# A change to a kernel

A Trainium2 kernel in raw Bass. Each change is traced through the code before it is run; then its result is given, and at the end why.

## The inputs

From the reference program:

~~~python
D_MODEL = 2048
BATCH = 1
SEQ = 256
DEPTH = 1
CONV_CH = 1024
CONV_K = 31
N_HEADS = 8
QK_NOPE = 128
QK_ROPE = 64
V_HEAD = 128
QK_HEAD = QK_NOPE + QK_ROPE
Q_LORA = 768
KV_LORA = 512
ATTN_CH = N_HEADS * V_HEAD
MIX_WIDTH = CONV_CH + ATTN_CH
IN_COLS = 2 * CONV_CH + Q_LORA + KV_LORA + QK_ROPE
ROPE_THETA = 10000.0
Q_BLOCK = 128
D_FF = ((8 * D_MODEL // 3 + 255) // 256) * 256
EPS = 1e-6
POOL_WIDTH = D_MODEL // 2
POOL_WINDOWS = (2, 4, 8, 16)
POOL_GROUP = POOL_WIDTH // len(POOL_WINDOWS)
LRU_WIDTH = D_MODEL // 2
LRU_HEADS = 8
LRU_HEAD_DIM = LRU_WIDTH // LRU_HEADS
CONV_WIDTH = 4
LRU_C = 8.0
MIX_WIDTH_2 = POOL_WIDTH + LRU_WIDTH
IN_PROJ_WIDTH = POOL_WIDTH + 2 * LRU_WIDTH
PEER_HEADS = 8
PEER_N_KEYS = 128
PEER_N_EXPERTS = PEER_N_KEYS * PEER_N_KEYS
PEER_D_KEY = 256
PEER_HALF = PEER_D_KEY // 2
PEER_TOPK = 16
PEER_CHUNK = 128
_drawn_inputs = setup_inputs
def setup_inputs(seed=0):
    out = dict(first_inputs(seed))
    for name, value in second_inputs(seed + 1).items():
        if name != "x":
            out[name + "_2"] = value
    return out
def setup_inputs(seed=0):
    import zlib
    import numpy as np
    out = dict(_drawn_inputs(seed))
    spreads = {}
    factors = {'conv_ln_b': 3.154,
     'norm1_g_2': 3.928,
     'pool_b_2': 7.617,
     'pool_scale_2': 18.987,
     'conv_b_2': 12.506,
     'gate_a_b_2': 64.0,
     'gate_x_b_2': 50.406,
     'norm2_g_2': 30.272,
     'norm_f_g_2': 7.851}
    for name, (base, spread) in spreads.items():
        noise = np.random.default_rng([zlib.crc32(name.encode()), seed]).standard_normal(out[name].shape)
        drawn = base * np.exp(spread * noise) if base else spread * noise
        out[name] = __import__('jax').numpy.asarray(drawn.astype(out[name].dtype))
    for name, factor in factors.items():
        out[name] = (out[name] * factor).astype(out[name].dtype)
    return out
~~~

## The kernel

This version passes the check below. Parts that the changes do not touch are left out, as marked.

~~~python
from contextlib import ExitStack
import numpy as np
import concourse.bass as bass
from concourse import mybir
ALU = mybir.AluOpType
ACT = mybir.ActivationFunctionType
AX = mybir.AxisListType
F32 = mybir.dt.float32
F32R = mybir.dt.float32r
I32 = mybir.dt.int32
U32 = mybir.dt.uint32
P = 128
S = 256
TT = S // P
D = 2048
DT = D // P
# ... lines 17 to 34 left out
PH = 8
NKEY = 128
TOPK = 16
HSLOTS = TT * TOPK
SLOTS = PH * HSLOTS
NEG = -3.0e38
HROWS = PH * TOPK
DENSE = 1024
GATHERED = D - DENSE
EARLY = 100
ADDED_ROWS = 114
PRODUCTS = TT * HROWS
def row_order():
    products = [("u", t, n, k) for t in range(TT) for n in range(PH) for k in range(TOPK)]
    sums = [("v", t, n, k) for t in range(TT) for n in range(PH) for k in range(TOPK)]
    order, taken, first = [], 0, 2 * TOPK
    for j, what in enumerate(products):
        order.append(what)
        if (j + 1 - first) * EARLY >= (taken + 1) * (PRODUCTS - first):
            order.append(sums[taken])
            taken += 1
# ... lines 56 to 62 stand in the diff
SCATTERED = ROW_AT["u", 1, 0, 8]
LATER = PRODUCTS + EARLY
ADDED_END = PRODUCTS + ADDED_ROWS
SUMMED_ROWS = PRODUCTS - ADDED_ROWS
ROWS_AT = {0: range(2), 2: range(2, 4), 8: range(4, 6), 20: range(6, 7), 24: range(7, 9), 31: range(9, 11), 37: range(11, 13),
           43: range(13, 17), SCATTERED: range(17, 18), LATER: range(18, 23)}
ROWS_LEFT = {SCATTERED: (4, 5, 6, 7, 8, 11, 12, 13, 14), LATER: range(18)}
ROWS_FREE = {2: 1, 8: 2, 20: 4, 24: 5, 31: 6, 37: 7, 43: PH}
ROWS_ALL = 23
ROWS_FROM = {}
ROWS_SIGNAL = [*range(18), *ROWS_LEFT[SCATTERED][0:5]]
def row_buffers():
    before, uses, count, plan = {}, {}, {}, []
    ring, base = [], 0
    for j, what in enumerate(ROW_ORDER):
        if j in ROWS_AT:
            turn = (j - base) % len(ring) if ring else 0
            kept = [b for b in [*ring[turn:], *ring[:turn]] if b not in ROWS_LEFT.get(j, ())]
            ring, base = [*ROWS_AT[j], *kept], j
        b = ring[(j - base) % len(ring)]
        signal = ROWS_SIGNAL[b]
        uses[signal] = uses.get(signal, 0) + 1
        user = row_user(*what)
        count[user] = count.get(user, 0) + 1
        plan.append((b, uses[signal], count[user], before.get(b, before.get(ROWS_FROM.get(b)))))
# ... lines 88 to 93 stand in the diff
    return min(SUMMED_ROWS, (m + 1) * SUMMED_ROWS // (NKEY - 6))
GROUP = 4
GROUPS = P // GROUP
TURNED = TOPK * (PH + 1)
def group_after(u, first):
    g, rest = divmod(u - first, 3)
    return g if rest == 0 and 0 <= g < GROUPS else None
RING = 4
TILE_HOMES = RING + 1
HIGHS = 3
UNIT = 2048
KU = 8
CG = 256
HCH = 16
CHUNKS = [(c, min(HCH, FT - c)) for c in range(0, FT, HCH)]
def unit_plan():
    seq = [("in1", 26, True), ("kraw", 1, False), ("ukv", HEADS // 2, False), ("uq", HEADS, False), ("out1", 16, True)]
    for j, (_, n) in enumerate(CHUNKS):
# ... lines 112 to 116 left out
    for name, n, split in seq:
        unit[name], piece[name], plain[name] = len(free), n_piece, n_plain
        for _ in range(n):
            loads.append({"uq": 4}.get(name, 1) + (loads[-RING] if len(loads) >= RING else 0))
            if split:
# ... lines 122 to 131 left out
NI = {name: n for n, (name, _) in enumerate(NORMS)}
WIDE = ("post", "ffn", "postf", "n1", "n2")
ADDED = ("post", "postf", "n2")
# ... lines 135 to 147 left out
    at, col = {}, 0
# ... lines 149 to 153 left out
def build(nc, A, out):
    PC, NPARAM = param_columns()
    with ExitStack() as ctx:
# ... lines 157 to 160 left out
        at = base
        for name, words in (("raw", RING * UNIT), ("whi", 4 * 1024), ("wlo", 4 * 1024), ("xhi", DT * S), ("xlo", DT * S),
                            ("res", DT * S), ("tmp", DT * S), ("mix", DT * S), ("arena", 10240), ("rest", 4736), ("spare", 960)):
            place[name] = at
            at += words * 4
        def sb(name, region, start, shape, dt=F32):
            return nc.alloc_sbuf_tensor_at(name, shape, dt, offset=place[region] + 4 * start)
# ... lines 168 to 176 left out
        def keep(name, shape, dt=F32):
# ... lines 178 to 185 left out
        small = keep("small", [P, 64])
        halfpi = keep("halfpi", [P, 1])
        expert = keep("expert", [P, SLOTS], I32)
        dots = keep("dots", [P, SLOTS])
# ... lines 190 to 205 left out
        conv_a = sb("conv_a", "arena", 0, [P, CT, S])
        conv_u = sb("conv_u", "arena", 2048, [P, CT, CPAD + S])
        q_lat = sb("q_lat", "arena", 4336, [P, QLT, S])
        kv_lat = sb("kv_lat", "arena", 5872, [P, KVT, S])
        k_raw = sb("k_raw", "arena", 6896, [P, S])
        sig = sb("sig", "arena", 7152, [P, 2, 2, S])
        sq_ln = sb("sq_ln", "arena", 2048, [P, CT, S])
        rot = sb("rot", "arena", 7152, [P, HEADS // 2, S])
        mean_b = sb("mean_b", "arena", 8176, [P, S])
        angle = sb("angle", "arena", 8432, [P, S])
        cosT = sb("cosT", "arena", 8688, [P, S])
        sinT = sb("sinT", "arena", 8944, [P, S])
        k_pe = sb("k_pe", "arena", 9200, [P, S])
# ... lines 219 to 221 left out
        v_tok = sb("v_tok", "xlo", 2048, [P, TT, HEADS * VH])
        h_split = sb("h_split", "arena", 0, [P, HCH, 2, S], F32R)
        hhi, hlo = h_split[:, :, 0, :], h_split[:, :, 1, :]
        silu = sb("silu", "arena", 2 * HCH * S, [P, 2, S])
        hid = sb("hid", "arena", 2 * HCH * S + 2 * S, [P, 2, S])
        LPAD = LCONV - 1
        p_u = sb("p_u", "arena", 0, [P, 8, WMAX + S])
        l_x = sb("l_x", "arena", 2176, [P, 8, LPAD + S])
        l_i = sb("l_i", "arena", 2176, [P, 8, S])
        l_gelu = sb("l_gelu", "arena", 4248, [P, 8, S])
        l_xc = sb("l_xc", "arena", 6296, [P, 8, S])
        win = sb("win", "arena", 8344, [P, WMAX + S])
        win2 = sb("win2", "arena", 8616, [P, WMAX + S])
        edge = sb("edge", "arena", 8888, [P, len(POOL_WINDOWS), WMAX])
        p_d = tmp[:, 0:8, :]
        l_m = tmp[:, 8:16, :]
# ... lines 238 to 243 stand in the diff
        homes = [("res", 0), ("res", D), ("tmp", D), ("arena", 2 * D), ("arena", 4 * D), ring[0]]
        homes += [("whi", 0), ("whi", D), ("wlo", 0), ("xlo", 0), ("xlo", D), ("wlo", D), ring[1]]
        homes += [ring[2], ring[3], ("mix", 0), ("mix", D), ("tmp", 0)]
        row = [sb(f"row{n}", region, start, [P, D]) for n, (region, start) in enumerate(homes)]
        homes = [*(("xhi", m * GATHERED) for m in range(4)), ("arena", 3 * D)]
        row += [sb(f"row{len(row) + n}", region, start, [P, GATHERED]) for n, (region, start) in enumerate(homes)]
        choice = sb("choice", "rest", choice_at, [P, TT, 2, HROWS])
        turned = sb("turned", "rest", turned_at, [P, 3, P])
        hot_homes = [("arena", 4 * D), ("arena", 4 * D + 2 * GROUP * NKEY), ("rest", sq_r_at)]
        hot_a = [sb(f"hot_a{m}", region, start, [P, GROUP, NKEY]) for m, (region, start) in enumerate(hot_homes)]
        hot_b = [sb(f"hot_b{m}", region, start + GROUP * NKEY, [P, GROUP, NKEY]) for m, (region, start) in enumerate(hot_homes)]
        HOTS = len(hot_homes)
        spread_all = sb("spread_all", "raw", 0, [P, TT, 5 * 16 * S])
        spread = [spread_all[:, t, 0:NKEY * P].rearrange("p (i c) -> p i c", i=NKEY) for t in range(TT)]
        tile_homes = [("arena", 2 * D), ("arena", 3 * D + DENSE), ("arena", 4 * D), ("arena", 4 * D + DENSE),
                      ("rest", choice_at)]
        high_homes = [("arena", 2 * D + DENSE), ("rest", choice_at + DENSE), ("rest", choice_at + 2 * DENSE)]
        v_tile = [sb(f"v_tile{m}", region, start, [P, DENSE]) for m, (region, start) in enumerate(tile_homes)]
        v_lo = [sb(f"v_lo{m}", region, start, [P, DENSE], F32R) for m, (region, start) in enumerate(tile_homes)]
        v_hi = [sb(f"v_hi{m}", region, start, [P, DENSE], F32R) for m, (region, start) in enumerate(high_homes)]
        spread_hi = sb("spread_hi", "spare", 0, [P, HIGHS, TT, P], F32R)
        low_homes = [("rest", 0), ("rest", TT * P), ("rest", choice_at + 3 * DENSE)]
        spread_lo = [sb(f"spread_lo{m}", region, start, [P, TT, P], F32R) for m, (region, start) in enumerate(low_homes)]
        gain_row = sb("gain_row", "raw", 2 * D, [P, D])
        gain_all = sb("gain_all", "raw", 3 * D, [P, D])
        scrap = sb("scrap", "raw", 0, [P, TT, D])
        diag = sb("diag", "rest", sq_sum_at, [P, 4, P])
        wq_homes = [("tmp", D), ("arena", 2 * D), ("arena", 4 * D), *ring, ("whi", 0), ("whi", D), ("wlo", 0)]
        wq_homes += [("xlo", 0), ("xlo", D), ("wlo", D), *ring[1:]]
        wq = [sb(f"wq{m}", region, start, [P, KU, 2, P]) for m, (region, start) in enumerate(wq_homes)]
        qh = sq_r
        sc = [sb(f"sc{t}", "xhi", t * 2 * PH * NKEY, [P, PH, 2, NKEY]) for t in range(TT)]
        work = sb("work", "spare", 0, [P, 2, NKEY])
# ... lines 277 to 286 left out
        pg_all = ctx.enter_context(nc.psum_tensor("pg", [P, 2048], F32))
        pl = [pl_all[:, n * 512:(n + 1) * 512] for n in range(4)]
        pg = [pg_all[:, n * 512:(n + 1) * 512] for n in range(4)]
        def parts(pair):
            v = pl_all[:, pair * 1024:(pair + 1) * 1024].rearrange("p (f h s) -> p f h s", f=2, h=2)
            return v[:, :, 0, :], v[:, :, 1, :]
        z_tok = pg_all
# ... lines 294 to 312 left out
        sq_added = sem("sq_added")
# ... lines 314 to 371 left out
        lam_exp = sem("lam_exp")
# ... lines 373 to 384 left out
        wq_in += [s for s in [sem(f"wq_in{n}") for n in range(1, PH)] for _ in range(2)]
# ... lines 386 to 397 left out
        row_signal = [sem(f"row_full{n}") for n in range(18)]
        row_full = [row_signal[ROWS_SIGNAL[n]] for n in range(ROWS_ALL)]
        dot_done = sem("dot_done")
        row_added = sem("row_added")
        row_summed = sem("row_summed")
        turned_done = sem("turned_done")
        turned_ready = sem("turned_ready")
        hot_ready = sem("hot_ready")
        hot_used = sem("hot_used")
        spread_ready = sem("spread_ready")
        tile_full = [*slot_full, x_in[0]]
        tile_hi, tile_lo = w_hi, w_lo
        spread_high, spread_low = x_hi, x_lo
        tile_used = sem("tile_used")
        dense_done = sem("dense_done")
# ... lines 413 to 419 stand in the diff
        fin_sq = sem("fin_sq")
        fin_inv = sem("fin_inv")
        fin_rstd = sem("fin_rstd")
        fin_out = sem("fin_out")
        stored = sem("stored")
        dve_step = sem("dve_step")
        const_step = sem("const_step")
        first_ready = const_step
        FIRST_READY = 4
        def landed(unit):
            return 16 * LOADS[unit]
        def tile_landed(m):
# ... lines 432 to 434 left out
        def sq_count(n, t4):
            return sum(8 if m in WIDE else -(-k // 4) for m, k in NORMS[:n]) + t4 + 1
        def tiles_before(n):
            return sum(k for m, k in NORMS[:n] if m not in LATE)
# ... lines 439 to 456 left out
        def _(sp):
            for c in range(4):
                sp.dma_start(res[:, 4 * c:4 * c + 4, :], A["x"][:, 4 * c:4 * c + 4, :]).then_inc(x_in[c], 16)
            sp.dma_start(par[:], A["par"]).then_inc(par_in, 16)
            def slot_free(unit, i=None, step=0):
                if unit < RING:
                    return
                split, count = FREE[unit - RING]
                s = w_lo if split else plain_used
                if i is None:
                    sp.wait_ge(s, count)
                else:
                    sp.wait_ge(s, i * step + (count - step))
            def split_unit(unit, src, k=KU):
                dst = raw[:, unit % RING, 0:k * CG].rearrange("p (k c) -> p k c", k=k)
                sp.dma_start(dst, src).then_inc(slot_full[unit % RING], 16)
# ... lines 473 to 478 left out
            def groups(unit, n, parts, halves_first=False):
# ... lines 480 to 484 left out
                with sp.Fori(1, n) as i:
                    for j, (w, cols, step, k0, k) in enumerate(parts):
# ... lines 487 to 491 left out
            for u in range(UNIT0["kraw"] + 1):
                slot_free(u)
                sp.dma_start(raw[:, u % RING, :], A["w_in"][u]).then_inc(slot_full[u % RING], 16)
                if u == 3:
                    sp.dma_start(angle[:].bitcast(I32), A["positions"].broadcast_to([P, S])).then_inc(pos_in, 16)
            for n in range(HEADS // 2):
# ... lines 498 to 500 left out
                sp.dma_start(plain(u, KVT, c), block_of(A["w_ukv"], 0, KVT, n * c, c)).then_inc(slot_full[u % RING], 16)
            for m in range(HEADS):
# ... lines 503 to 505 left out
                for a in range(2):
                    for at, c, m in ((a * NOPE, 0, NOPE), (2 * NOPE + a * ROPE, NOPE, ROPE)):
                        src = block_of(A["w_uq"], half * QLT // 2, QLT // 2, (2 * n + a) * QK + c, m)
                        sp.dma_start(w[:, :, at:at + m], src).then_inc(slot_full[u % RING], 16)
            groups(UNIT0["out1"], 4, [(A["w_out"], j * CG, 2 * CG, 0, KU) for j in range(2)], True)
            for j, (t0, n) in enumerate(CHUNKS):
# ... lines 512 to 519 left out
            for n, w in enumerate(("gate_a_w_2", "gate_x_w_2")):
                u = UNIT0["gates"] + n
                slot_free(u)
                sp.dma_start(plain(u, 8, P), A[w][0].rearrange("h p c -> p h c")).then_inc(slot_full[u % RING], 16)
            for n in range(8, 12):
                if n == 11:
                    u = UNIT0["pool"]
                    slot_free(u)
                    sp.dma_start(plain(u, 4, 2, 2 * P), A["pool_w_2"][0].rearrange("g (k p) c -> p g k c", p=P))\
                        .then_inc(slot_full[u % RING], 16)
                group(in2_unit(n), A["w_in_2"], IN2_COLS[n])
            groups(UNIT0["out2"], 4, [(A["w_out_2"], j * CG, 2 * CG, 0, KU) for j in range(2)])
            sp.wait_ge(lru_y, 8)
            sp.dma_start(gain_d[:], A["norm2_g_2"].broadcast_to([P, D])).then_inc(zgain_in, 16)
            sp.wait_ge(pool_done, 4)
            sp.dma_start(keysT[:], A["peer_keys_2"]).then_inc(keys_in, 16)
            for m in range(15):
                if 3 <= m < 7:
                    slot_free(W0 + m - 3)
                elif m == 7:
                    sp.wait_ge(piece_used, PIECE0["out2"] + 32)
                elif m >= 13:
# ... lines 542 to 548 stand in the diff
                    sp.wait_ge(hot_used, TT * GROUPS)
                    sp.wait_ge(row_added, ADDED_ROWS)
                elif m >= TILE_HOMES:
                    sp.wait_ge(tile_used, m - TILE_HOMES + 1)
                if m == GAIN_AT:
                    sp.dma_start(gain_row[0:1, :], A["norm_f_g_2"].rearrange("(a n) -> a n", a=1)).then_inc(gain_in, 16)
                sp.dma_start(v_tile[m % TILE_HOMES][:], A["peer_v_dense"][m]).then_inc(tile_full[m % TILE_HOMES], 16)
            for t in range(TT):
                for q in range(4):
                    sp.wait_ge(fin_out, 4 * t + q + 1)
                    sp.dma_start(out[0, t * P:(t + 1) * P, q * 512:(q + 1) * 512], acc[:, t, q * 512:(q + 1) * 512])\
                        .then_inc(stored, 16)
            sp.wait_ge(stored, 4 * 16 * TT)
        @block.gpsimd
        def _(pool):
# ... lines 564 to 593 left out
            for m, name in enumerate(ADDED):
                sq = {"post": mix, "postf": mix}.get(name)
                n = sq_count(NI[name], -1)
                if m:
                    pool.wait_ge(norm_sum, NI[ADDED[m - 1]] + 1)
                pool.wait_ge(norm_sq, n + 2)
                a, b = (sq_r[:, 0], sq_r[:, 1]) if sq is None else (sq[:, 0:2, :], sq[:, 2:4, :])
                nc.gpsimd.tensor_tensor(sq_sum[:], a, b, ALU.add).then_inc(sq_added, 1)
                pool.wait_ge(sq_added, 6 * m + 1)
                with pool.Fori(1, 3) as i:
                    for j in range(2):
                        pool.wait_ge(norm_sq, i * 2 + (n + j + 1))
                        pool.sem_inc(pool_step, 1)
                        a = sq_r[:, j] if sq is None else two_tiles(sq, j, i)
                        nc.gpsimd.tensor_tensor(sq_sum[:], sq_sum[:], a, ALU.add).then_inc(sq_added, 1)
                        pool.wait_ge(sq_added, i * 2 + (6 * m + j))
                        pool.sem_inc(pool_step, 1)
                pool.wait_ge(norm_sq, n + 7)
# ... lines 612 to 617 stand in the diff
                    pool.wait_ge(sel_first, 1)
                elif (table == "u" and k == 0) or j == 8:
                    pool.wait_ge(sel_ready, t * PH + n + 1)
                if j == 0:
                    pool.wait_ge(tok_r, 8)
                if j in ROWS_FREE:
# ... lines 624 to 634 stand in the diff
            def norm_total(n, sq, t0=0, t1=None):
                tiles = NORMS[n][1]
                if n:
                    pe.wait_ge(norm_inv, n)
                for t in range(t0, t1 or tiles):
                    if t % 4 == 0:
                        pe.wait_ge(norm_sq, sq_count(n, t // 4))
                    last = mm(pnorm, ones[:], sq[:, t, :], start=(t == 0), stop=(t == tiles - 1))
                if (t1 or tiles) == tiles:
                    last.then_inc(norm_sum, 1)
            def wide_total(name):
                n = NI[name]
                pe.wait_ge(norm_inv, n)
                pe.wait_ge(sq_added, 6 * (ADDED.index(name) + 1))
# ... lines 649 to 720 left out
            def layer(piece, turns, ready, done=0, first=0, **k):
                with pe.Fori(first, turns) as i:
                    for j in range(2):
                        pe.wait_ge(ready, i * 2 + (done + j + 1))
# ... lines 725 to 749 left out
            def keys_values(n):
# ... lines 751 to 758 left out
                for tt in range(TT):
# ... lines 760 to 833 left out
            def pair(n, between):
# ... lines 835 to 857 left out
            pair(0, between_0)
            pair(1, between_1)
            pair(2, between_2)
            pair(3, between_3)
# ... lines 862 to 867 left out
            for c, (t0, n) in enumerate(CHUNKS):
# ... lines 869 to 933 left out
            def queries(n, halves=(0, 1), tokens=range(TT), done=wq_used):
                bank, cols, width = pl[n % 2], tokens[0] * P, len(tokens) * P
                for half in halves:
# ... lines 937 to 946 left out
                    if half == 1:
                        last.then_inc(done, 1)
            def peer_scores(n, tokens=range(TT)):
# ... lines 950 to 955 left out
                for t in tokens:
                    for half in range(2):
                        m = 2 * t + half
                        last = mm(pl[2 + n % 2][:, m * P:(m + 1) * P], qh[:, n % 2, half, t * P:(t + 1) * P],
                                  keysT[:, half * PH + n, :], start=True, stop=True)
# ... lines 961 to 981 left out
            for t in range(TT):
# ... lines 983 to 991 left out
            for n in range(2, PH):
# ... lines 993 to 995 left out
            peer_scores(PH - 1)
            def add_row(t, n, k):
                b, use, at, _ = ROW_PLAN[ROW_AT["v", t, n, k]]
                pe.wait_ge(diag_ready, at)
                pe.wait_ge(row_full[b], 16 * use)
                for c, width in ((1024, 512), (1536, 512)):
                    last = mm(pl_all[:, c:c + width], diag[:, (at - 1) % 4, :], row[b][:, c - DENSE:c - DENSE + width],
                              start=at == 1, stop=at == ADDED_ROWS, skip_group_check=True)
                last.then_inc(row_added, 1)
            def turn(t):
                pe.wait_ge(weight_ready, PH // 2 * (t + 1))
                if t:
                    pe.wait_ge(spread_ready, GROUPS)
                for m, src in enumerate((choice[:, t, 0, :], choice[:, t, 1, :], dots[:, t * HROWS:(t + 1) * HROWS])):
                    last = nc.tensor.transpose(pl[0][:, m * P:(m + 1) * P], src, ident[:])
                last.then_inc(turned_done, 1)
            def spread_group(t, g):
# ... lines 1013 to 1021 left out
                for c in range(GROUP):
                    last = mm(bank[:, c * NKEY:(c + 1) * NKEY], a[:, c, :], b[:, c, :], start=True, stop=True)
                last.then_inc(hot_used, 1)
            def dense(m):
                def part(weights, columns, first, final):
                    for t in range(TT):
                        for h in range(2):
                            last = mm(pg[2 * t + h], weights(t), columns[:, h * 512:(h + 1) * 512], start=(first and m == 0),
                                      stop=(final and m == NKEY - 1), skip_group_check=True)
# ... lines 1031 to 1047 left out
            pe.wait_ge(sc_ready, 2 * PH)
            u = 0
            for table, t, n, k in ROW_ORDER[:LATER]:
                if table == "v":
                    add_row(t, n, k)
                    continue
# ... lines 1054 to 1061 left out
            for g in range(GROUPS):
                spread_group(1, g)
                if (g + 1) * added // GROUPS > g * added // GROUPS:
                    add_row(*ROW_ORDER[LATER + g * added // GROUPS][1:])
            pe.wait_ge(spread_ready, TT * GROUPS)
            for m in range(NKEY):
# ... lines 1068 to 1070 left out
            pe.wait_ge(tile_used, NKEY)
            pe.sem_inc(dense_done, 1)
        @block.scalar
        def _(act):
            activation = nc.scalar.activation
            def copy(o, i):
                return nc.scalar.activation(o, i, ACT.Copy)
# ... lines 1078 to 1091 left out
            def weights_hi(unit, piece, k=KU, i=None, step=0, halves=(0, 1), after=None, parts=(0, 1)):
                for half in halves:
# ... lines 1094 to 1096 left out
                    for f in parts:
                        n = piece + 2 * half + f
                        if after:
                            act.wait_ge(hi_used, after)
                        elif n >= 4:
                            act.wait_ge(piece_used, n - 3 if i is None else i * step + (n - 3))
                        copy(whi[:, n % 4, 0:k, :], w[:, :, f, :]).then_inc(w_hi, 1)
            def input_hi(ready, gain, unit, piece, after):
                def square(t):
                    activation(tmp[:, t:t + 2, :], res[:, t:t + 2, :], ACT.Square).then_inc(norm_sq, 1)
                for t in range(0, DT, 2):
                    if t >= 12:
                        weights_hi(unit, piece, halves=(0,), after=after, parts=(t // 2 - 6,))
                    act.wait_ge(ready, t // 2 + 1)
                    activation(xhi[:, t, :], res[:, t, :], ACT.Copy, scale=col(gain, t))
                    activation(xhi[:, t + 1, :], res[:, t + 1, :], ACT.Copy, scale=col(gain, t + 1)).then_inc(x_hi, 1)
                    if t < 12:
                        square(t)
                weights_hi(unit, piece, halves=(1,), after=after, parts=(0,))
                square(12)
                square(14)
                weights_hi(unit, piece, halves=(1,), after=after, parts=(1,))
# ... lines 1119 to 1122 left out
            for f in range(8, DT):
                activation(mix[:, f, :], res[:, f, :], ACT.Copy, scale=col("pre_mix_norm", f)).then_inc(x_gain, 1)
            weights_hi(UNIT0["in1"], PIECE0["in1"], halves=(0,), parts=(0,))
            norm_root(NI["x"])
            for t in range(0, DT, 2):
                act.wait_ge(norm_out, t + 2)
                copy(xhi[:, t:t + 2, :], mix[:, t:t + 2, :]).then_inc(x_hi, 1)
# ... lines 1130 to 1132 left out
            def in1_out(g):
                act.wait_ge(piece_used, PIECE0["in1"] + 4 * (g + 1))
                a, b = PAIRS[g % 2]
                if g < 8:
                    j = g // 2
                    if g % 2 == 0:
                        dst, fn = conv_a[:, 2 * j:2 * j + 2, :], ACT.Copy
# ... lines 1140 to 1143 left out
                else:
                    j = g - 8
                    dst, fn = (kv_lat[:, 2 * j:2 * j + 2, :] if j < 2 else q_lat[:, 2 * j - 4:2 * j - 2, :]), ACT.Copy
# ... lines 1147 to 1149 left out
            for g in range(1, len(IN1_COLS)):
                weights_hi(UNIT0["in1"] + 2 * g, PIECE0["in1"] + 4 * g)
                in1_out(g - 1)
                if g == 2:
                    act.wait_ge(freq_done, 1)
                    copy(small[:, 32:33], pg[0][:, 0:1]).then_inc(freq_read, 1)
# ... lines 1156 to 1168 left out
            copy(k_raw[:], pl[2][:, 0:S]).then_inc(in1_ready, 1)
            norm_root(NI["q"])
            for n in range(HEADS // 2):
                act.wait_ge(plain_used, PLAIN0["ukv"] + n + 1)
                copy(k_nope[:, 2 * n:2 * n + 2, :], two(pl[n])).then_inc(kv_ready, 1)
                if n % 2:
                    for a in range(2):
                        copy(v_tok[:, a, n // 2 * 512:(n // 2 + 1) * 512], pg[a][:]).then_inc(kv_ready, 1)
            def queries_out(n):
                act.wait_ge(qpe_done, n + 1)
                copy(q_pe[:, n, :], pg[0][:, 0:S]).then_inc(q_ready, 1)
                act.wait_ge(plain_used, PLAIN0["uq"] + 2 * n + 2)
                copy(q_nope[:, 2 * n:2 * n + 2, :], two(pl[n % 2])).then_inc(q_ready, 1)
# ... lines 1182 to 1188 left out
            def exponentials(hd):
# ... lines 1190 to 1194 left out
                activation(prob[:, b:b + P], score[:, b:b + P], ACT.Exp, bias=small[:, m:m + 1],
                           accum_out=small[:, m + 2:m + 3]).then_inc(exp_ready, 1)
                activation(prob[:, b + P:b + 3 * P], score[:, b + P:b + 3 * P], ACT.Exp, bias=small[:, m + 1:m + 2],
                           accum_out=small[:, m + 3:m + 4]).then_inc(exp_ready, 1)
            def prob_out(hd):
# ... lines 1200 to 1202 left out
                copy(probT[:, hd % 2 * 512:hd % 2 * 512 + 3 * P], pg[1 + hd % 2][:, 0:3 * P]).then_inc(pT_ready, 1)
            def outputs(hd):
                act.wait_ge(o_done, hd + 1)
                copy(mix[:, 8 + hd, :], pg[1 + hd % 2][:, 0:S]).then_inc(o_ready, 1)
# ... lines 1207 to 1209 left out
            def out1_hi(t):
                copy(xhi[:, t:t + 2, :], mix[:, t:t + 2, :]).then_inc(x_hi, 1)
# ... lines 1212 to 1259 left out
            def gains(a, name, norm, g, i=None):
                done = sq_count(NI[norm], g)
                act.wait_ge(norm_sq, done if i is None else i * 2 + done)
                for f in range(2):
# ... lines 1264 to 1269 left out
                    last = activation(d, d, ACT.Copy, scale=gain)
                last.then_inc(gained, 1)
            def layer(name, turns, copied, ready, src, sq, next_weights):
                u, n = UNIT0[name], PIECE0[name]
                def out(g, i=None):
                    done = n + 6 if g == 0 and i is None else n + 4 * (g + 1)
                    act.wait_ge(piece_used, done if i is None else i * 8 + done)
                    copy(two_tiles(src, g, i), parts(g % 2)[0]).then_inc(copied, 1)
# ... lines 1278 to 1293 left out
            for c, (t0, n) in enumerate(CHUNKS):
                u, pc = UNIT0[f"gu{c}"], PIECE0[f"gu{c}"]
                def gate_out(i=None):
                    done = pc + 6 if i is None and c == 0 else pc + 4
                    act.wait_ge(piece_used, done if i is None else i * 8 + done)
                    act.wait_ge(mul_ready, pairs + 1 if i is None else i + (pairs + 1))
                    copy(silu[:], parts(0)[0]).then_inc(gate_copied, 1)
                    act.wait_ge(gate_scaled, pairs + 2 if i is None else i + (pairs + 2))
                    activation(silu[:], silu[:], ACT.Silu).then_inc(silu_ready, 1)
                def hidden_hi(at, i=None):
                    act.wait_ge(mul_ready, pairs + at + 2 if i is None else i + (pairs + at + 2))
                    d = hhi[:, 2 * at:2 * at + 2, :] if i is None else hhi[:, bass.ds(i * 2 + 2 * at, 2), :]
                    copy(d, hid[:]).then_inc(hid_hi, 1)
# ... lines 1307 to 1333 left out
                after = f"gu{c + 1}" if c + 1 < len(CHUNKS) else "in2a"
                weights_hi(UNIT0[after], PIECE0[after])
# ... lines 1336 to 1339 left out
            activation(small[:, 0:8], small[:, 0:8], ACT.Exp, scale=-1.0).then_inc(lam_exp, 1)
# ... lines 1341 to 1360 left out
            for hd in range(8):
                activation(l_m[:, hd, :], l_r[:, hd, :], ACT.Tanh, scale=small[:, 16 + hd:17 + hd]).then_inc(decay, 1)
            act.wait_ge(decay, 8)
            for hd in range(8):
                activation(l_r[:, hd, :], l_r[:, hd, :], ACT.Exp, scale=small[:, 8 + hd:9 + hd]).then_inc(decay, 1)
# ... lines 1366 to 1374 left out
            for t in range(0, DT, 4):
                act.wait_ge(*((pool_y, t + 4) if t < 8 else (lru_y, t - 4)))
                copy(xhi[:, t:t + 4, :], mix[:, t:t + 4, :]).then_inc(x_hi, 1)
# ... lines 1378 to 1380 left out
            def query_squares(g, i=None):
                act.wait_ge(z_scaled, g + 1 if i is None else i * 2 + (g + 1))
                if g >= 2 or i is not None:
                    k = 6 * ADDED.index("n2") + g - 2
                    act.wait_ge(sq_added, max(k, 6 * ADDED.index("n2") + 1) if i is None else i * 2 + k)
# ... lines 1386 to 1401 left out
            def query_copy(n, tokens=range(TT), done=wq_used, ready=wq_ready):
                act.wait_ge(done, 1 if done is q0_done else n + 1)
                if n >= 2:
                    act.wait_ge(sc_done, n)
                c = slice(tokens[0] * P, (tokens[-1] + 1) * P)
                copy(qh[:, n % 2, :, c], pl[n % 2].rearrange("p (f s) -> p f s", f=2)[:, :, c]).then_inc(ready, 1)
            def score_copy(n, tokens=range(TT)):
                act.wait_ge(sc_done, 1 if n == 0 and tokens[0] == 0 else n + 2)
                bank = four(pl[2 + n % 2])
                for t in tokens:
                    copy(sc[t][:, n], bank[:, 2 * t:2 * t + 2]).then_inc(sc_ready, 1)
            def gate_exp(t, n):
                act.wait_ge(sel_max, t * PH + n + 1)
                at = t * HROWS + n * TOPK
# ... lines 1416 to 1422 stand in the diff
                at = ROW_PLAN[ROW_AT["v", t, n, k]][2]
                if k <= 1:
                    act.wait_ge(weight_ready, t * PH // 2 + n // 2 + 1)
                if at > 4:
                    act.wait_ge(row_added, at - 4)
                c = t * HROWS + n * TOPK + k
                activation(diag[:, (at - 1) % 4, :], ident[:], ACT.Copy, scale=dots[:, c:c + 1]).then_inc(diag_ready, 1)
            def final_root(t):
                act.wait_ge(fin_inv, t + 1)
                activation(small[:, 36 + t:37 + t], small[:, 34 + t:35 + t], ACT.Sqrt).then_inc(fin_rstd, 1)
            query_copy(0, (0,), q0_done, q0_ready)
            score_copy(0, (0,))
            act.wait_ge(rstd_T, 1)
            copy(small[:, 56:56 + TT], pl[3][:, 0:TT * P].rearrange("p (t c) -> p t c", t=TT)[:, :, 0]).then_inc(rstd_tok, 1)
            for m in range(8):
                act.wait_ge(tok_T, m + 1)
                t, f4 = m // 4, m % 4
                copy(acc[:, t, f4 * 512:(f4 + 1) * 512], pg[f4] if t == 0 else pl[3 - m % 2]).then_inc(tok_r, 1)
# ... lines 1441 to 1445 left out
            for n in range(3, PH):
# ... lines 1447 to 1455 left out
            score_copy(PH - 1)
            def turned_copy(t):
                act.wait_ge(turned_done, t + 1)
                copy(turned[:], pl[0][:, 0:3 * P].rearrange("p (m c) -> p m c", m=3)).then_inc(turned_ready, 1)
            def spread_copy(t, g):
                act.wait_ge(hot_used, t * GROUPS + g + 1)
                bank = pg[g % 3] if t else pl[g % 2]
                copy(spread[t][:, :, g * GROUP:(g + 1) * GROUP].rearrange("p i c -> p c i"),
                     bank[:].rearrange("p (c i) -> p c i", c=GROUP)).then_inc(spread_ready, 1)
            def first_keys(g):
                if g >= HOTS:
                    act.wait_ge(hot_used, g - HOTS + 1)
                a = hot_a[g % HOTS]
                for c in range(GROUP):
                    token = g * GROUP + c
                    last = activation(a[:, c, :], iota[:], ACT.Abs, scale=-1.0, bias=turned[:, 0, token:token + 1])
# ... lines 1472 to 1485 stand in the diff
                    turned_copy(0)
                    act.wait_ge(turned_ready, 1)
                    act.wait_ge(row_added, sum(ROW_ORDER[j][0] == "v" for j in range(SCATTERED)))
                    first_keys(0)
                g = group_after(u, TURNED + 8)
                if g is not None:
                    if g + 1 < GROUPS:
                        first_keys(g + 1)
                    spread_copy(0, g)
                u += 1
            def high_tile(m):
                if m >= HIGHS:
                    act.wait_ge(tile_used, m - HIGHS + 1)
                act.wait_ge(tile_full[m % TILE_HOMES], tile_landed(m))
                copy(v_hi[m % HIGHS][:], v_tile[m % TILE_HOMES][:]).then_inc(tile_hi, 1)
            def high_weights(m):
                copy(spread_hi[:, m % HIGHS], spread_all[:, :, m * P:(m + 1) * P]).then_inc(spread_high, 1)
            gelu_dots(PH - 1)
            for j in range(2):
                weight_matrix(*ROW_ORDER[LATER + j][1:])
            turned_copy(1)
            added = ADDED_ROWS - EARLY
            for g in range(GROUPS):
                at = g * added // GROUPS
                if (g + 1) * added // GROUPS > at and at + 2 < added:
                    weight_matrix(*ROW_ORDER[LATER + at + 2][1:])
# ... lines 1512 to 1514 left out
            act.wait_ge(spread_ready, TT * GROUPS)
            high_weights(0)
            activation(small[:, 60:61], halfpi[:], ACT.Sqrt)
            def square(t, c, at):
                activation(scrap[:, t, c], acc[:, t, c], ACT.Square, accum_out=small[:, at:at + 1]).then_inc(fin_sq, 1)
            act.wait_ge(hot_used, TT * GROUPS)
            act.wait_ge(row_added, ADDED_ROWS)
            for m in range(1, NKEY):
                high_tile(m)
                high_weights(m)
                if m == NKEY // 2:
                    act.wait_ge(sums_ready, 1)
                    square(0, slice(DENSE, D), 41)
                if m - HIGHS in GAIN_TILES:
                    q = GAIN_TILES.index(m - HIGHS)
                    act.wait_ge(gain_ready, q + 1)
                    copy(gain_all[:, q * 512:(q + 1) * 512], pl[2 + q % 2]).then_inc(gain_copied, 1)
            act.wait_ge(sums_ready, 2)
            square(1, slice(DENSE, D), 43)
            for t in range(TT):
                act.wait_ge(y_ready, t + 1)
                square(t, slice(0, DENSE), 40 + 2 * t)
            for t in range(TT):
                final_root(t)
        @block.vector
        def _(dve):
# ... lines 1541 to 1600 left out
            norm_scale(NI["x"], D)
# ... lines 1602 to 1625 left out
            def trig():
# ... lines 1627 to 1629 left out
                link(V.tensor_scalar(a_, c_, small[:, 32:33], None, ALU.mult))
# ... lines 1631 to 1674 left out
            def head_scores(hd):
# ... lines 1676 to 1685 left out
                V.tensor_reduce(small[:, 48:49], score[:, b:b + P], AX.X, ALU.max)
                link(V.tensor_reduce(small[:, 49:50], score[:, b + P:b + 3 * P], AX.X, ALU.max))
                V.tensor_scalar(small[:, m:m + 2], small[:, 48:50], -1.0, None, ALU.mult).then_inc(s_max, 1)
            def normalise(hd):
# ... lines 1690 to 1693 left out
                link(V.reciprocal(small[:, r:r + 2], small[:, m:m + 2]))
                link(V.tensor_scalar(prob[:, b:b + P], prob[:, b:b + P], small[:, r:r + 1], None, ALU.mult))
                V.tensor_scalar(prob[:, b + P:b + 3 * P], prob[:, b + P:b + 3 * P], small[:, r + 1:r + 2], None, ALU.mult)\
# ... lines 1697 to 1761 left out
            def residual(n, ready, next_gain, name, unit, piece, turn):
                dve.wait_ge(gained, 8 * turn)
                norm_scale(n, D)
# ... lines 1765 to 1785 left out
            for c, (t0, n) in enumerate(CHUNKS):
# ... lines 1787 to 1818 left out
                if c == 0:
                    norm_scale(NI["ffn"], D)
# ... lines 1821 to 1853 left out
            V.scalar_tensor_tensor(small[:, 0:8], lam, -1.0, lam, ALU.mult, ALU.max).then_inc(lam_abs, 1)
            V.memset(p_u[:, :, 0:WMAX], 0.0)
            V.memset(l_x[:, :, 0:LPAD], 0.0)
            for g, w in enumerate(POOL_WINDOWS):
# ... lines 1858 to 1871 left out
            norm_scale(NI["n1"], D)
            in2_out(0)
            dve.wait_ge(lam_exp, 1)
            y, s8, s2, ser = small[:, 0:8], small[:, 24:32], small[:, 16:24], small[:, 8:16]
# ... lines 1876 to 1976 left out
            norm_scale(NI["n2"], D)
# ... lines 1978 to 2000 left out
            def choose(t, n):
# ... lines 2002 to 2005 left out
                at = t * HROWS + n * TOPK
# ... lines 2007 to 2022 left out
                V.scalar_tensor_tensor(expert[:, at:at + TOPK], first, float(NKEY), second, ALU.mult, ALU.add).then_inc(sel_ready, 1)
                dve.wait_ge(sel_ready, t * PH + n + 1)
            def product(t, n, k):
                b, use, _, _ = ROW_PLAN[ROW_AT["u", t, n, k]]
                at = t * HROWS + n * TOPK + k
                dve.wait_ge(row_full[b], 16 * use)
                V.tensor_tensor_reduce(row[b][:], row[b][:], z_tok[:], 1.0, 0.0, ALU.mult, ALU.add, dots[:, at:at + 1])\
                    .then_inc(dot_done, 1)
            def sum_row(t, n, k):
                b, use, count, _ = ROW_PLAN[ROW_AT["v", t, n, k]]
                at = t * HROWS + n * TOPK + k
                dve.wait_ge(row_full[b], 16 * use)
                if t == 0 and at == ADDED_ROWS:
                    dve.wait_ge(row_added, ADDED_ROWS)
                if count > 1:
                    dve.wait_ge(row_summed, count - 1)
                a = pl_all[:, 0:GATHERED] if t else pl_all[:, DENSE:]
                if (t, n, k) == (1, 0, 0):
                    V.tensor_scalar(a, row[b][:, 0:GATHERED], dots[:, at:at + 1], None, ALU.mult).then_inc(row_summed, 1)
                else:
                    V.scalar_tensor_tensor(a, row[b][:, 0:GATHERED], dots[:, at:at + 1], a, ALU.mult, ALU.add).then_inc(row_summed, 1)
            def add_sums(t):
                dve.wait_ge(row_summed, SUMMED_ROWS if t else HROWS - ADDED_ROWS)
                a = acc[:, t, DENSE:]
                V.tensor_tensor(a, a, pl_all[:, 0:GATHERED] if t else pl_all[:, DENSE:], ALU.add).then_inc(sums_ready, 1)
            def hot_group(t, g):
                n = t * GROUPS + g
                if n == 0:
                    dve.wait_ge(row_added, sum(ROW_ORDER[j][0] == "v" for j in range(SCATTERED)))
# ... lines 2052 to 2056 left out
                full = [P, GROUP, NKEY]
# ... lines 2058 to 2065 left out
            def add_dense(t):
                dve.wait_ge(dense_done, 1)
                a = acc[:, t, 0:DENSE]
                V.tensor_tensor(a, a, pg_all[:, t * 1024:t * 1024 + DENSE], ALU.add).then_inc(y_ready, 1)
            def row_weights(pair):
                first = pair * 2 * TOPK
                s2 = small[:, 8 * (pair % 2):8 * (pair % 2) + 2]
                g3 = gate[:, first:first + 2 * TOPK].rearrange("p (s k) -> p s k", k=TOPK)
                dve.wait_ge(sel_exp, 2 * pair + 2)
# ... lines 2075 to 2077 left out
                dve.wait_ge(act_ready, pair + 1)
                w = slice(first, first + 2 * TOPK)
                V.tensor_tensor(dots[:, w], gate[:, w], dots[:, w], ALU.mult).then_inc(weight_ready, 1)
            def final_scale(t):
                total = small[:, 34 + t:35 + t]
                link(V.tensor_tensor(total, small[:, 40 + 2 * t:41 + 2 * t], small[:, 41 + 2 * t:42 + 2 * t], ALU.add))
                link(V.tensor_scalar(total, total, 1.0 / D, EPS, ALU.mult, ALU.add))
                V.reciprocal(small[:, 34 + t:35 + t], small[:, 34 + t:35 + t]).then_inc(fin_inv, 1)
            def final_rows(t):
                dve.wait_ge(gain_copied, 5)
                dve.wait_ge(fin_rstd, t + 1)
                for q in range(4):
                    c = slice(q * 512, (q + 1) * 512)
                    V.scalar_tensor_tensor(acc[:, t, c], acc[:, t, c], small[:, 36 + t:37 + t], gain_all[:, c], ALU.mult, ALU.mult)\
                        .then_inc(fin_out, 1)
            def experts(n_first, n_last, halves, done):
# ... lines 2094 to 2109 left out
                V.scalar_tensor_tensor(expert[:, m], choice[:, 0, 0, m], float(NKEY), choice[:, 0, 1, m], ALU.mult, ALU.add)\
                    .then_inc(done, 1)
# ... lines 2112 to 2119 left out
            experts(8, 16, [work[:, m, :].rearrange("p (k j) -> p k j", k=8) for m in range(2)], sel_ready)
            dve.wait_ge(sel_ready, 1)
            dve.wait_ge(rstd_tok, 1)
            dve.wait_ge(zgain_in, 16)
            dve.wait_ge(tok_r, 4)
            V.scalar_tensor_tensor(z_tok[:], z_tok[:], small[:, 56:57], gain_d[:], ALU.mult, ALU.mult).then_inc(z_ready, 1)
            dve.wait_ge(z_ready, 1)
            for i in range(2 * PH):
                t, n = divmod(i, PH)
                if i == PH:
                    dve.wait_ge(tok_r, 8)
                    dve.wait_ge(dot_done, HROWS)
                    V.scalar_tensor_tensor(z_tok[:], acc[:, 1, :], small[:, 57:58], gain_d[:], ALU.mult, ALU.mult)\
# ... lines 2133 to 2139 stand in the diff
                        best_keys(*divmod(i + 1, PH))
                    if k == (6 if i else 10) and i + 1 < 2 * PH:
                        choose(*divmod(i + 1, PH))
                    g = group_after(i * TOPK + k, TURNED + 4)
                    if g is not None:
                        hot_group(0, g)
            row_weights(PH - 1)
            dve.wait_ge(weight_ready, PH)
            for g in range(GROUPS):
                hot_group(1, g)
            def low_tile(m):
                dve.wait_ge(tile_hi, PIECES + m + 1)
# ... lines 2152 to 2159 left out
            for m in range(NKEY):
                low_tile(m)
                low_weights(m)
                for table, t, n, k in ROW_ORDER[ADDED_END + r:ADDED_END + rows_by(m)]:
# ... lines 2164 to 2168 left out
            for t in range(TT):
                add_dense(t)
            for t in range(TT):
# ... lines 2172 to 2178 left out
def laid_out(inputs):
# ... lines 2180 to 2191 left out
    a["peer_wq_2"] = np.stack([block(w, m % 2 * KU, KU, m // 2 * CG, CG).reshape(P, UNIT) for m in range(2 * PH)])
    a["peer_keys_2"] = np.concatenate([a[name][0].transpose(2, 0, 1) for name in ("peer_keys1_2", "peer_keys2_2")], 1)
    v = a["peer_v_2"][0]
    a["peer_v_dense"] = v[:, 0:DENSE].reshape(NKEY, NKEY, DENSE).transpose(1, 0, 2)
    a["peer_v_rows"] = v[:, DENSE:]
    return a
def kernel(**inputs):
# ... lines 2199 to 2207 left out
    out = nc.dram_tensor("out", (1, S, D), F32, kind="ExternalOutput").ap()
# ... lines 2209 to 2211 left out
~~~

## The check

Each version is built for the chip and then run in the instruction-level simulator with its race detector on. The run must end, and the outputs must be finite and agree with the reference within bounds. A version can fail by a data race, a semaphore race, a deadlock, NaN or inf, wrong values, a read of memory that it has not written, or a refusal by the build. The simulator fills memory that was never written with NaN and refuses most reads of bytes that still belong to an earlier tile. The race detector takes semaphore waits and drains, with what follows from them, as order. Queue order serves between TensorE's matmuls and transposes, except in the row-tile case below; on another engine it does not order a compute instruction's write after an earlier compute instruction's read, whatever the distance. It also counts as data races, when nothing orders them, two engines on one PSUM bank and 32-partition quadrant, reads included; two matmuls from different row tiles of one tiling mode into one bank and quadrant; and two Pool instructions in which different Q7 cores both read or both write the same 16 partitions, the cores being counted from each operand's start partition. A wait on an engine's compute instruction covers its earlier compute instructions. Most reads of SBUF or PSUM bytes last written under another tensor's name are refused, padding included.

## Change 1, to the kernel above

~~~diff
--- before.py
+++ after.py
@@ -56,7 +56,7 @@
     return order + sums[taken:]
 def row_user(table, t, n, k):
     if table == "u":
-        return "dot"
+        return "split" if t and k % 4 == 1 else "dot"
     return "add" if t * HROWS + n * TOPK + k < ADDED_ROWS else "sum"
 ROW_ORDER = row_order()
 ROW_AT = {what: j for j, what in enumerate(ROW_ORDER)}
@@ -88,6 +88,11 @@
         before[b] = (user, count[user])
     return plan
 ROW_PLAN = row_buffers()
+SHARED = PH * TOPK // 4
+def dots_by(heads):
+    return [sum(row_user("u", *divmod(n, PH), k) == user for n in range(heads) for k in range(TOPK)) for user in ("dot", "split")]
+def shared_row(j, after):
+    return [r for r, what in enumerate(ROW_ORDER) if row_user(*what) == "split" and min(r + after, LATER + 3) == j]
 GAIN_AT = 80
 GAIN_TILES = (100, 102, 106, 108)
 def rows_by(m):
@@ -238,6 +243,7 @@
         l_r = mix[:, 8:16, :]
         acc = sb("acc", "arena", 0, [P, TT, D])
         keysT = sb("keysT", "tmp", 0, [P, 2 * PH, NKEY])
+        z_copy = sb("z_copy", "arena", TT * D + 2 * PH * NKEY, [P, D])
         gain_d = sb("gain_d", "arena", TT * D + 2 * PH * NKEY, [P, D])
         W0 = UNIT0["out2"] + 16
         ring = [("raw", (W0 + m) % RING * UNIT) for m in range(4)]
@@ -413,7 +419,10 @@
         sums_ready = sem("sums_ready")
         diag_ready = sem("diag_ready")
         y_ready = sem("y_ready")
-        used_by = {"dot": dot_done, "add": row_added, "sum": row_summed}
+        shared_done, SHARED_DONE = lam_exp, 2
+        shared_ready, SHARED_READY = sq_added, 6 * len(ADDED)
+        z_copied = lam_exp
+        used_by = {"split": shared_done, "dot": dot_done, "add": row_added, "sum": row_summed}
         act_ready = sem("act_ready")
         weight_ready = sem("weight_ready")
         z_ready = sem("z_ready")
@@ -542,7 +551,8 @@
                     sp.wait_ge(wq_used, 3)
                 sp.dma_start(wq[m][:].rearrange("p k f c -> p (k f c)"), A["peer_wq_2"][m]).then_inc(wq_in[m], 16)
             sp.wait_ge(sel_ready, TT * PH)
-            sp.wait_ge(dot_done, PRODUCTS)
+            sp.wait_ge(dot_done, PRODUCTS - SHARED)
+            sp.wait_ge(shared_done, SHARED_DONE + SHARED)
             sp.wait_ge(row_added, EARLY)
             for m in range(NKEY):
                 if m == 2:
@@ -612,6 +622,12 @@
                 a = sq_r[:, 0] if sq is None else two_tiles(sq, 6)
                 nc.gpsimd.tensor_tensor(sq_sum[:], sq_sum[:], a, ALU.add).then_inc(sq_added, 1)
             assert steps[0] == FIRST_READY
+            def shared_product(r):
+                b, use, count, _ = ROW_PLAN[r]
+                if count == 1:
+                    pool.wait_ge(z_copied, 2)
+                pool.wait_ge(row_full[b], 16 * use)
+                nc.gpsimd.tensor_tensor(row[b][:], row[b][:], z_copy[:], ALU.mult).then_inc(shared_ready, 1)
             for j, (table, t, n, k) in enumerate(ROW_ORDER):
                 b, _, _, before = ROW_PLAN[j]
                 if j == 0:
@@ -624,11 +640,13 @@
                     pool.wait_ge(wq_used, ROWS_FREE[j])
                 if before:
                     user, count = before
-                    pool.wait_ge(used_by[user], count)
+                    pool.wait_ge(used_by[user], count + (SHARED_DONE if user == "split" else 0))
                 at = t * HROWS + n * TOPK + k
                 dst, rows = (row[b][:], A["peer_u_2"][0]) if table == "u" else (row[b][:, 0:GATHERED], A["peer_v_rows"])
                 nc.gpsimd.indirect_dma_start(dst, None, rows, bass.IndirectOffsetOnAxis(ap=expert[:, at:at + 1], axis=0))\
                     .then_inc(row_full[b], 16)
+                for r in shared_row(j, 6):
+                    shared_product(r)
         @block.tensor
         def _(pe):
             mm = nc.tensor.matmul
@@ -1416,7 +1434,10 @@
                 g = gate[:, at:at + TOPK]
                 activation(g, g, ACT.Exp, scale=small[:, 56 + t:57 + t]).then_inc(sel_exp, 1)
             def gelu_dots(pair):
-                act.wait_ge(dot_done, (pair + 1) * 2 * TOPK)
+                done, shared = dots_by(2 * pair + 2)
+                act.wait_ge(dot_done, done)
+                if shared:
+                    act.wait_ge(shared_done, SHARED_DONE + shared)
                 d = dots[:, pair * 2 * TOPK:(pair + 1) * 2 * TOPK]
                 activation(d, d, ACT.Gelu_apprx_tanh).then_inc(act_ready, 1)
             def weight_matrix(t, n, k):
@@ -1472,14 +1493,27 @@
                 last.then_inc(first_ready, 1)
                 act.wait_ge(first_ready, FIRST_READY + 2 * g + 1)
                 activation(a[:], a[:], ACT.Relu, scale=-1.0, bias=ones[:, 0:1]).then_inc(first_ready, 1)
+            def shared_sum(r):
+                b, _, count, _ = ROW_PLAN[r]
+                _, t, n, k = ROW_ORDER[r]
+                at = t * HROWS + n * TOPK + k
+                act.wait_ge(shared_ready, SHARED_READY + count)
+                activation(row[b][:], row[b][:], ACT.Copy, accum_out=dots[:, at:at + 1]).then_inc(shared_done, 1)
             u = 0
-            for table, t, n, k in ROW_ORDER[:LATER]:
+            for j, (table, t, n, k) in enumerate(ROW_ORDER[:LATER + 4]):
+                for r in shared_row(j, 3):
+                    shared_sum(r)
+                if j >= LATER:
+                    continue
                 if table == "v":
                     weight_matrix(t, n, k)
                     continue
                 i = u // TOPK
                 if k == 0 and i % 2 == 0 and i >= 4:
                     gelu_dots(i // 2 - 1)
+                if u == HROWS:
+                    act.wait_ge(z_ready, 2)
+                    copy(z_copy[:], z_tok[:]).then_inc(z_copied, 1)
                 if k == 9 and 2 <= i + 1 < 2 * PH:
                     gate_exp(*divmod(i + 1, PH))
                 if u == TURNED:
@@ -2133,7 +2167,8 @@
                         .then_inc(z_ready, 1)
                     dve.wait_ge(z_ready, 2)
                 for k in range(TOPK):
-                    product(t, n, k)
+                    if row_user("u", t, n, k) == "dot":
+                        product(t, n, k)
                     if k == 1 and i % 2 == 0 and i:
                         row_weights(i // 2 - 1)
                     if k == (3 if i else 8) and i + 1 < 2 * PH:
~~~

### Trace

1. Hunks in order.
   - `row_user`: rows `("u", 1, n, k)` with `k % 4 == 1` change user from "dot" to "split".
   - `SHARED = 32`, `dots_by` and `shared_row` are new helpers.
   - `z_copy` is new, in `arena` at word `TT*D + 2*PH*NKEY` = 6144, 2048 words, on the bytes of `gain_d`.
   - Semaphores: `shared_done` and `z_copied` are both `lam_exp`; `shared_ready` is `sq_added`.
   - SP: its wait on 256 products is split into `dot_done` 224 and `shared_done` 34.
   - Pool: `shared_product` multiplies a row by `z_copy`. It is called after the DMA of index r+6. The reuse wait gets an offset for "split".
   - ACT: `gelu_dots` waits on two counts. `shared_sum` runs at index r+3. At `u == HROWS`, `z_tok` is copied to `z_copy`.
   - DVE: `product` is skipped for split rows.

2. Counts. Split k values are 1, 5, 9, 13 over 8 heads with t=1, so 32 rows, equal to `SHARED`. DVE keeps 256-32 = 224 increments of `dot_done`, and SP waits on 224. `dots_by(8)` gives (128, 0), and the guard `if shared` skips the second wait. `dots_by(10)` gives (152, 8); head pair 8, 9 has 32 rows, 8 of them split, 24 dots. `dots_by(16)` gives (224, 32). The DVE wait `dot_done >= HROWS` at i = 8 concerns only the 128 rows of t=0, all "dot". The counts agree.

3. Semaphore reuse. `lam_exp` gets one increment from `activation(small[:, 0:8], ..., ACT.Exp, ...)`, and DVE waits for 1. The copy makes it 2, and the sums make it 3 to 34. All are ACT increments in one program order, so wait value 2 + count names a single instruction. `sq_added` ends its norm use at 6*3 = 18, all from Pool. Products raise it to 19 to 50, and `shared_sum` waits for 18 + count. Norm waits reach at most 18, which later increments do not precede. Both reuses close.

4. Can the new loop of Pool and ACT stall? ACT reaches index r+3 and waits for the product, which Pool issues after its DMA of index r+6. From `SCATTERED` on, the ring has row 17 plus the 9 kept of 18, minus none, that is rows 17, 0 to 3, 9, 10, 15, 16: nine in all. The DMA of r+6 then reuses the buffer of index r-3. That user is a sum, dot or split. If split, its `shared_sum` stands at ACT index r, before r+3. If "add", its `weight_matrix` stands at index r-3. Neither depends on the product of r. Earlier rings from index 43 on are longer. Split rows begin only at t=1, far beyond index 43.

5. `gelu_dots` and order on ACT. For pair 4 it is called at i = 10, k = 0. The last split row of the pair is head 9, k = 13, three products earlier; its `shared_sum` is at index r+3. The next head's k = 0 lies at least three indices after r, and `shared_row` runs at the top of the loop body, so the sum precedes the wait. The last split row is product 253, with 98 sums before it (221*100/224 = 98.66), so its index is 351. ACT sums it at 354, inside the loop. Pool multiplies at min(357, 359) = 357. No deadlock appears here.

6. First write and read of `z_copy`. The writer is `copy(z_copy[:], z_tok[:]).then_inc(z_copied, 1)` after `act.wait_ge(z_ready, 2)`. The second increment of `z_ready` comes from the DVE scale that reads `gain_d`, so the overwrite of `gain_d` is ordered after its last printed read. Pool waits `z_copied` 2 when `count == 1`, and later products follow it. The name read is the name written. Pool's operands `row[b]` and `z_copy` are both SBUF, so Pool does not touch PSUM.

7. What does the ACT copy read, and who else is on those banks? `z_tok = pg_all` is PSUM, [P, 2048] F32, four banks over all four quadrants. After the scale, DVE does `dve.wait_ge(z_ready, 2)` and goes into `for k in range(TOPK)`. The first trip is k = 0, user "dot", so `product(1, 0, 0)` runs. It waits only `row_full[b]`, then does `V.tensor_tensor_reduce(row[b][:], row[b][:], z_tok[:], ...)`, which reads the same four banks. Does anything hold it until the ACT copy is over? DVE has no printed wait on `z_copied` there. The row's DMA waits for `sel_ready`, `tok_r` and the earlier user of its buffer, none of which is the copy. Pool waits for `z_copied` only at the first split product, six indices after row (1, 0, 1), by which time the DMAs of (1, 0, 0) and several following rows are issued.

8. Is the opposite order imposed, copy after the product? ACT waits only `z_ready` 2 before the copy, and that increment precedes the product. So the copy and `product(1, 0, 0)` both follow `z_ready` 2 with no edge between them. `product` for k = 2 and 3 is in the same position. The Trainium skill's PSUM page says two engines on one bank and 32-partition quadrant at once collide even when both only read, ScalarE with VectorE included, and colliding reads return wrong data. The check counts reads on both sides as a data race. This is followed to a failure.

9. Remaining place: reuse of `z_copy`. Row 22 is [P, 1024] at `arena` 3*D = 6144, the first half of `z_copy`. At `LATER` = 356 the ring becomes rows 18 to 22, so row 22 is loaded at index 360. Its `before` is None, since `ROWS_FROM` is empty and it has no earlier use. The last Pool product, for row 351, is issued at index 357 and reads `z_copy`. Indices 358, 359 and 360 use rows 20, 21 and 22 with no `before`, and no wait for `shared_ready` stands between. Program order on Pool does not make a DMA's write wait for an earlier read, so this is a second likely write-after-read race. `v_tile1` at 3*D + DENSE is guarded by SP's wait for all of `shared_done`.

10. Other accesses. `shared_sum` reads what the product wrote, after `shared_ready`, and the next load of that buffer waits `shared_done` with offset 2. `row_weights` waits `act_ready`, which follows `gelu_dots`. These close.

11. Weighing. Nothing found blocks the build or stalls the run, and the counts hold. The ACT copy of `z_tok` against the DVE products on the same PSUM banks is unordered in either direction on every schedule and is met first, at the start of t=1. The row 22 load over `z_copy` comes later and is of the same kind. The forecast is a data race, first as a PSUM bank conflict between ScalarE and VectorE reads.

Verdict before the run: it fails with a data race (chance of passing: 4 in 100).

### Result

The version failed with a data race.

~~~text
PsumBankConflict: PSUM bank conflict (core 0): DVE READ(pg) and the earlier Activation READ(pg) both use PSUM bank 4, partitions 0-31, and nothing orders them: the earlier instruction is Activation instruction #888 and engine DVE is only synchronized with Activation instructions through #880.
Prior Instruction I-12356 : ACT Activation wait:S[z_ready]>=2 out=[dt.float32@z_copy_103_set:[[2048, 128], [1, 2048]]] in=[dt.float32@pg_set:[[2048, 128], [1, 2048]], 0, 1, 0] func=ActivationFunctionType.Copy  update:S[lam_exp]++1
Current Instruction I-16558 : DVE TENSOR_TENSOR_REDUCE wait:S[row_full0]>=224 out=[dt.float32@row0_105_set:[[2048, 128], [1, 2048]], dt.float32@dots_62_set+128:[[256, 128], [1, 1]]] in=[dt.float32@row0_105_set:[[2048, 128], [1, 2048]], dt.float32@pg_set:[[2048, 128], [1, 2048]], 0, 1] isa_opcode=174 verify=True op_name=TENSOR_TENSOR_REDUCE rd1_en=True subdim=0 shape=CustomDveShape.TTSS imm2=0.0 row=1 perf_max=0 stateful=False 
~~~

## Trying a fix

Steps 7 and 8 found this: Activation #888 is the `z_copy` copy, I-16558 is `product(1, 0, 0)`, both reading `pg`, bank 4. DVE must wait for `z_copied` 2. Step 9's load of row 22 likewise needs all 32 Pool products finished, `shared_ready` 50.

~~~diff
--- before.py
+++ after.py
@@ -642,4 +642,6 @@
                     user, count = before
                     pool.wait_ge(used_by[user], count + (SHARED_DONE if user == "split" else 0))
+                if b == ROWS_ALL - 1:
+                    pool.wait_ge(shared_ready, SHARED_READY + SHARED)
                 at = t * HROWS + n * TOPK + k
                 dst, rows = (row[b][:], A["peer_u_2"][0]) if table == "u" else (row[b][:, 0:GATHERED], A["peer_v_rows"])
@@ -2167,4 +2169,5 @@
                         .then_inc(z_ready, 1)
                     dve.wait_ge(z_ready, 2)
+                    dve.wait_ge(z_copied, 2)
                 for k in range(TOPK):
                     if row_user("u", t, n, k) == "dot":
~~~

The second `lam_exp` increment now precedes every DVE product of t=1, and the copy itself needs only `z_ready` 2, already given, so no cycle forms. Row 22 is first loaded at index 360, after the last product was issued at 357, so Pool's wait for 50 can be met. The remaining risk is a hazard in left-out lines between split rows and the regions that later replace them; the printed waits seem to cover it. Chance of passing: 84 in 100.

The patched version passed the check.

The run confirms that the two waits together suffice for the check; the patched version was not run on a chip. Neither was tested alone, so the wait for row 22 is not proven needed. The patch cures the fault: it keeps the copy and all 32 split rows, and gives up the overlap of the copy with VectorE's first products of t=1. At later loads of row 22 the wait is already met.

## Why change 1 failed

The deciding rule is the check's, which counts two engines on one PSUM bank and quadrant as a race when nothing orders them, reads included. In the kernel before the change, the printed lines have no ScalarE read of `z_tok` beside the products. Row 22 was loaded over `gain_d`, whose last printed read comes before those products.

The fault would also be met on a chip where the two reads overlap: the Trainium skill's PSUM page reports error 1004 and mostly wrong data for a ScalarE read against a VectorE read (this kernel: not run).

The trace in hindsight. The forecast was right. Steps 7 and 8 decided it, down to `product(1, 0, 0)` as the reader.

Step 4 is false where it says "the 9 kept of 18": at `SCATTERED` the ring holds 17 rows, 9 leave, and 8 are kept. With row 17 that still makes nine, so its conclusion about r-3 stands.

The second fault in step 9, row 22 loaded at index 360 over `z_copy`, was shown by no run: the failing run stopped at the PSUM pair, and the patched version already held a wait for it. By the code it is likely real, since program order on Pool does not hold a DMA's write behind an earlier read. The patched version leaves the counts of steps 2 and 3 as they were, and its pass agrees with them.

To carry over. When a change gives a second engine a read of a PSUM tile, check that a wait or a drain, or what follows from them, orders it against every other engine's accesses to that bank and quadrant, since both being reads does not make it safe. Where the new buffer lies on bytes reused later, also find what orders the next write there after all of its readers.
